# A change to a kernel

A Trainium2 kernel in Tile. Each change is traced through the code before it is run; then its result is given, and at the end why.

## The inputs

From the reference program:

~~~python
D_MODEL = 1024
BATCH = 1
SEQ = 256
DEPTH = 2
N_A = (DEPTH + 1) // 2
N_B = DEPTH // 2
HEAD_DIM = 64
A_GROUPS = 3
A_HEADS_PER_GROUP = 5
A_HEADS = A_GROUPS * A_HEADS_PER_GROUP
A_WIDTH = A_HEADS * HEAD_DIM
DILATED_PATTERNS = ((128, 1), (512, 4), (2048, 16))
QUERY_BLOCK = 128
ROT_DIM = HEAD_DIM // 4
ROPE_THETA = 500000.0
NEG_INF = -1e30
CHUNK = 128
GMLP_HALF = 2 * D_MODEL
GMLP_GROUPS = 8
N_EXPERT_GROUPS = 4
EXPERTS_PER_GROUP = 4
N_EXPERTS = N_EXPERT_GROUPS * EXPERTS_PER_GROUP
TOP_K_INNER = 2
D_EXPERT = 256
EPS = 1e-6
kernel_name = "hybrid_dilated_attn_gmlp_hmoe_encoder"
_drawn_inputs = setup_inputs
def setup_inputs(seed: int = 0) -> dict:
    key = jax.random.key(seed)
    ks = jax.random.split(key, 24)
    f32 = jnp.float32
    def nrm(k, shape, fan_in, s=1.0):
        return jax.random.normal(k, shape, f32) * (s * fan_in ** -0.5)
    def gain(k, shape):
        return 1.0 + 0.02 * jax.random.normal(k, shape, f32)
    D = D_MODEL
    return {
        "x": jax.random.normal(ks[0], (BATCH, SEQ, D), f32),
        "c": jax.random.normal(ks[1], (BATCH, D), f32),
        "norm_mix": gain(ks[2], (DEPTH, D)),
        "norm_ffn": gain(ks[3], (DEPTH, D)),
        "w_ada": nrm(ks[4], (DEPTH, D, 6 * D), D, 0.5),
        "b_ada": 0.01 * jax.random.normal(ks[5], (DEPTH, 6 * D), f32),
        "a_w_qkv": nrm(ks[6], (N_A, D, 3 * A_WIDTH), D),
        "a_w_o": nrm(ks[7], (N_A, A_WIDTH, D), A_WIDTH),
        "b_w_in": nrm(ks[8], (N_B, D, 2 * GMLP_HALF), D),
        "b_v_gain": gain(ks[9], (N_B, GMLP_HALF)),
        "b_w_s": nrm(ks[10], (N_B, GMLP_GROUPS, CHUNK, CHUNK), CHUNK),
        "b_b_s": 1.0 + 0.01 * jax.random.normal(ks[11], (N_B, GMLP_GROUPS, CHUNK), f32),
        "b_w_o": nrm(ks[12], (N_B, GMLP_HALF, D), GMLP_HALF),
        "r_w_group": nrm(ks[13], (DEPTH, D, N_EXPERT_GROUPS), D),
        "r_b_group": 0.01 * jax.random.normal(ks[14], (DEPTH, N_EXPERT_GROUPS), f32),
        "r_w_expert": nrm(ks[15], (DEPTH, N_EXPERT_GROUPS, D, EXPERTS_PER_GROUP), D),
        "r_b_expert": 0.01 * jax.random.normal(ks[16], (DEPTH, N_EXPERT_GROUPS, EXPERTS_PER_GROUP), f32),
        "e_w_gate": nrm(ks[17], (DEPTH, N_EXPERTS, D, D_EXPERT), D),
        "e_w_up": nrm(ks[18], (DEPTH, N_EXPERTS, D, D_EXPERT), D),
        "e_w_down": nrm(ks[19], (DEPTH, N_EXPERTS, D_EXPERT, D), D_EXPERT),
        "final_norm": gain(ks[20], (D,)),
    }
def setup_inputs(seed=0):
    import zlib
    import numpy as np
    out = dict(_drawn_inputs(seed))
    spreads = {}
    factors = {'norm_mix': 4.728,
     'norm_ffn': 3.771,
     'b_ada': 2.864,
     'b_v_gain': 8.0,
     'b_b_s': 8.0,
     'r_b_group': 5.013,
     'r_b_expert': 8.0,
     'final_norm': 2.951}
    for name, (base, spread) in spreads.items():
        noise = np.random.default_rng([zlib.crc32(name.encode()), seed]).standard_normal(out[name].shape)
        drawn = base * np.exp(spread * noise) if base else spread * noise
        out[name] = __import__('jax').numpy.asarray(drawn.astype(out[name].dtype))
    for name, factor in factors.items():
        out[name] = (out[name] * factor).astype(out[name].dtype)
    return out
~~~

## The kernel

This version passes the check below. Parts that the changes do not touch are left out, as marked.

~~~python
from contextlib import ExitStack
import concourse.bass as bass
import concourse.tile as tile
from concourse import mybir
from concourse._compat import with_exitstack
F32 = mybir.dt.float32
F32R = mybir.dt.float32r
BF16 = mybir.dt.bfloat16
I32 = mybir.dt.int32
U32 = mybir.dt.uint32
AF = mybir.ActivationFunctionType
OP = mybir.AluOpType
AX = mybir.AxisListType
PSUM = bass.MemoryType.PSUM
P = 128
D = 1024
T = 256
DC = D // P
NB = T // P
NH = 15
HD = 64
NE = 16
CAP = 32
SL = 2 * CAP
NEG = -1e30
EPS = 1e-6
W8, W4, K1 = 18, 8, 8
W2 = 8
F_Y = (4, 0, 0, 0)
RG = 0
I_LN = 1
W3 = 2
QA = 1
A_B = ((3, 0, 0, 0), (0, 0, 0, 0))
A_C = (1, 4, 6)
LB = 0
A_G = (1, 2, 1, 1, 1)
A_J = (1, 2, 3, 4, 5, 6, 7)
A_V, A_S, A_O = (3, 4, 6, 7), (0, 1, 1, 1, 1, 1, 1, 1, 1, 1, 1, 1, 1), (0, 0, 0, 1, 1, 1, 1, 1)
A_E = ((0, 0, 0, 0, 0, 0, 0, 0), (0, 0, 0, 0, 0, 0, 0, 0))
ON_PE = (tuple(range(12, 24)), tuple(range(0, 8)))
C_ID, C_IOTA, C_I16, C_G16, C_COS, C_SIN, C_FOLD, C_N = 0, 128, 160, 176, 192, 208, 224, 256
K_B, K_NORM, K_VG, K_C, K_S, K_N = 0, 96, 128, 144, 152, 160
@with_exitstack
def encoder(ctx: ExitStack, tc: tile.TileContext, a: dict, out: bass.AP, dbg=None):
    nc = tc.nc
    ctx.enter_context(tc.manual_schedule())
    const = ctx.enter_context(tc.tile_pool(name="const", bufs=1))
    w8 = ctx.enter_context(tc.tile_pool(name="w8", bufs=W8))
    w4 = ctx.enter_context(tc.tile_pool(name="w4", bufs=W4))
    k1 = ctx.enter_context(tc.tile_pool(name="k1", bufs=K1))
    sm = ctx.enter_context(tc.tile_pool(name="sm", bufs=3))
    ps = ctx.enter_context(tc.tile_pool(name="ps", bufs=1, space=PSUM))
    def big(name, shape=(P, 2048), dt=F32):
        return w8.tile(list(shape), dt, name=name, tag="w8")
    def mid(name, shape=(P, D), dt=F32):
        return w4.tile(list(shape), dt, name=name, tag="w4")
    def small(name, shape=(P, T), dt=F32):
        return k1.tile(list(shape), dt, name=name, tag="k1")
    def warm(n):
        p = bank("warm")
        for _ in range(n):
            mm(p, zeros.to_broadcast([P, P]), zeros.to_broadcast([P, 512]), start=True, stop=True)
    def load(name, src, shape=(P, 2048)):
        t = big(name, shape)
        nc.sync.dma_start(t, src)
        return t
    def bank(name, shape=(P, 512)):
        return ps.tile(list(shape), F32, name=name, tag="b", bufs=4)
    def bank2(name, shape=(P, 1024)):
        return ps.tile(list(shape), F32, name=name, tag="s", bufs=2)
    mm = nc.tensor.matmul
    V, S, G = nc.vector, nc.scalar, nc.gpsimd
    def rows(src, n):
        return bass.AP(tensor=src.tensor, offset=src.offset, ap=[[0, P], [1, n]])
    X = [const.tile([P, D], F32, name=f"X{b}") for b in range(NB)]
    cact = const.tile([P, D], F32, name="cact")
    cz = const.tile([P, DC, 37], F32, name="cz")
    G.memset(cz, 0.0)
    cst = const.tile([P, C_N], F32, name="cst")
    cols = const.tile([P, K_N], F32, name="cols")
    nc.sync.dma_start(cols, a["cols"])
    nc.sync.dma_start(cst, a["cst"][:, 0:C_N])
    trif = small("trif", (P, P))
    nc.sync.dma_start(trif, a["cst"][:, C_N:C_N + P])
    for b in range(NB):
        nc.sync.dma_start(X[b], a["x"][b * P:(b + 1) * P, :])
    rb = const.tile([P, 48], F32, name="rb")
    ident = cst[:, C_ID:C_ID + P]
    iota = cst[:, C_IOTA:C_IOTA + CAP]
    junk = const.tile([P, 512], BF16, name="junk")
    nhalf = const.tile([P, 1], F32, name="nhalf")
    G.memset(nhalf, -0.5)
    tri = const.tile([P, P], BF16, name="tri")
    G.tensor_copy(tri, trif)
    ones = const.tile([P, 1], BF16, name="ones")
    G.memset(ones, 1.0)
    zeros = const.tile([P, 1], BF16, name="zeros")
    G.memset(zeros, 0.0)
    sg = [const.tile([P, NB, 2, SL], F32, name=f"sg{i}") for i in range(2)]
    for t in sg:
        G.memset(t, 0.0)
    sx = const.tile([P, NB, 2, SL], F32R, name="sx")
    G.memset(sx.bitcast(F32), 0.0)
    modc = [const.tile([P, 48], F32, name=f"modc{l}") for l in range(2)]
    GS = {}
    FN, fin = [], []
    ada_next = [0]
    gt = {}
    def ada_cols(l, i):
        if i < 8:
            return (i, 8 + i)
        if i < 12:
            return (16 + 2 * (i - 8), 17 + 2 * (i - 8))
        if i < 20:
            return (24 + i - 12, 32 + i - 12)
        return (40 + 2 * (i - 20), 41 + 2 * (i - 20))
    def gains(l, f, j0, j1):
        if (l, f) not in GS:
            GS[l, f] = (const.tile([P, DC], F32, name=f"G{l}{f}"), const.tile([P, DC], F32, name=f"B{l}{f}"))
        g, b = GS[l, f]
        sh, sc = (24, 32) if f else (0, 8)
        kb = K_B + 48 * l
        kn = K_NORM + 16 * l + 8 * f
        for j in [slice(j0, j1)]:
            o = lambda base: slice(base + j0, base + j1)
            V.tensor_tensor(g[:, j], modc[l][:, o(sc)], cols[:, o(kb + sc)], op=OP.add)
            V.scalar_tensor_tensor(g[:, j], g[:, j], 1.0, cols[:, o(kn)], op0=OP.add, op1=OP.mult)
            V.tensor_tensor(b[:, j], modc[l][:, o(sh)], cols[:, o(kb + sh)], op=OP.add)
    def row_gate(l, f):
        ada_upto(24 * l + (24 if f else 12))
        c0 = 40 if f else 16
        col = sm.tile([P, DC], F32, name="gcol")
        V.tensor_tensor(col, modc[l][:, c0:c0 + 8], cols[:, K_B + 48 * l + c0:K_B + 48 * l + c0 + 8], op=OP.add)
        g = mid("gt")
        row_of(g, col)
        gt[l, f] = g
    def row_of(out, col):
        for h in range(2):
            p = bank("pgt", (P, 4, P))
            for j in range(4):
                nc.tensor.transpose(p[:, j, :], col[:, 4 * h + j:4 * h + j + 1].to_broadcast([P, P]), ident)
            S.activation(out[:, h * 512:(h + 1) * 512], p.rearrange("p a b -> p (a b)"), AF.Copy)
    ada_wait = []
    def ada_load(n):
        for _ in range(n):
            l, i = divmod(ada_next[0], 24)
            ada_next[0] += 1
            ada_wait.append((l, i, load("wada", a["w_ada"][l, i])))
    def ada(n, ahead=0):
        for _ in range(n):
            if not ada_wait:
                ada_load(1)
            l, i, w = ada_wait.pop(0)
            if i in ON_PE[l]:
                ada_mm(l, i, w)
            else:
                ada_tile(l, i, w)
                if i == 19:
                    gains(l, 1, 0, 8)
        if ahead > len(ada_wait):
            ada_load(ahead - len(ada_wait))
    acc, rows_done = {}, []
    def ada_mm(l, i, w):
        i0, i1 = ON_PE[l][0], ON_PE[l][-1]
        if i == i0:
            acc[l] = bank("pada")
        e = 5 - (i - i0) // 2
        for q in range(4):
            k = 4 * (i % 2) + q
            mm(acc[l][q * 32:(q + 1) * 32, :], cz[:, k, e:e + 32], w[:, q * 512:(q + 1) * 512], start=(i == i0),
               stop=(i == i1), skip_group_check=True)
        if i == i1:
            t = mid("arow", (P, 512))
            S.activation(t, acc[l], AF.Copy)
            rows_done.append((l, i0 // 2, (i1 + 1 - i0) // 2, t))
    def ada_close():
        while rows_done:
            l, r0, n, t = rows_done.pop(0)
            p = bank("pcol", (P, 4, n))
            for q in range(4):
                mm(p[:, q, :], t[:, q * P:(q + 1) * P], cst[:, C_FOLD:C_FOLD + n], start=True, stop=True)
            V.tensor_copy(modc[l][:, 4 * r0:4 * (r0 + n)].rearrange("p (r q) -> p q r", q=4), p)
            gains(l, 0 if r0 == 0 else 1, 0, 8)
    def ada_tile(l, i, w):
        for h, c in enumerate(ada_cols(l, i)):
            V.scalar_tensor_tensor(w[:, h * D:(h + 1) * D], w[:, h * D:(h + 1) * D], 1.0, cact, op0=OP.mult, op1=OP.mult,
                                   accum_out=modc[l][:, c:c + 1])
    def ada_upto(n):
        while ada_next[0] - len(ada_wait) < n:
            ada(1)
        ada_close()
    def square(src, n, ss):
        S.activation(junk, src[:, n * 512:(n + 1) * 512], AF.Square, scale=1.0 / 32.0,
                     accum_out=ss[:, n:n + 1])
    def rstd(ss):
        V.scalar_tensor_tensor(ss[:, 2:3], ss[:, 0:1], EPS, ss[:, 1:2], op0=OP.add, op1=OP.add)
        r = sm.tile([P, 1], F32, name="rstd")
        G.tensor_tensor(r, ss[:, 2:3], nhalf, op=OP.pow)
        return r
    def sums():
        return [sm.tile([P, 3], F32, name="ss") for b in range(NB)]
    def turn_x(xT, b, h, eng):
        p = bank("ptr", (P, 4, P))
        for j in range(4):
            nc.tensor.transpose(p[:, j, :], X[b][:, (4 * h + j) * P:(4 * h + j + 1) * P], ident)
        o = xT[:, 4 * h:4 * h + 4, b * P:(b + 1) * P]
        if eng is S:
            S.activation(o, p, AF.Copy)
        else:
            eng.tensor_copy(o, p)
    def turn_all(squares=True):
        xT = big("xT", (P, DC, T))
        for h in range(2):
            for b in range(NB):
                turn_x(xT, b, h, V if h == squares else S)
                if squares and h == 0:
                    square(X[b], 1, fin[b])
        return xT, [rstd(fin[b]) for b in range(NB)]
    def row_scale(rs):
        p = bank("prs", (P, T))
        for b in range(NB):
            nc.tensor.transpose(p[:, b * P:(b + 1) * P], rs[b].to_broadcast([P, P]), ident)
        r = small("rsr")
        V.tensor_copy(r, p)
        return r
    def natural(x):
        return x.rearrange("p (m r) -> p r m", r=2)
    def parity(x):
        return x.rearrange("p (r m) -> p r m", r=2)
    def modulate(l, j, xT, rsr, hx, w, n, done=None):
        g, bb = GS[l, 0]
        t = small("hj")
        if l:
            V.scalar_tensor_tensor(t, xT[:, j, :], g[:, j:j + 1], rsr, op0=OP.mult, op1=OP.mult)
        else:
            V.scalar_tensor_tensor(parity(t), natural(xT[:, j, :]), g[:, j:j + 1], natural(rsr), op0=OP.mult,
                                   op1=OP.mult)
        fresh = not done
        if fresh:
            done = mid("whi", dt=F32R), mid("wlo", dt=F32R)
            S.activation(done[0][:, :n], w, AF.Copy)
        S.activation(hx[0][:, j, :], t, AF.Identity, bias=bb[:, j:j + 1])
        V.scalar_tensor_tensor(hx[1][:, j, :], t, bb[:, j:j + 1], hx[0][:, j, :].bitcast(F32), op0=OP.add,
                               op1=OP.subtract)
        if fresh:
            V.tensor_tensor(done[1][:, :n], w, done[0][:, :n].bitcast(F32), op=OP.subtract)
        return [done]
    def split(w, n, m=P):
        hi, lo = mid("whi", dt=F32R), mid("wlo", dt=F32R)
        S.activation(hi[:m, :n], w, AF.Copy)
        V.tensor_tensor(lo[:m, :n], w, hi[:m, :n].bitcast(F32), op=OP.subtract)
        return hi, lo
    def residual(y, g, b, n):
        sl = slice(n * 512, (n + 1) * 512)
        t = mid("rt", (P, 512))
        V.tensor_tensor(t, y[:, sl], g[:, sl], op=OP.mult)
        V.tensor_tensor(X[b][:, sl], X[b][:, sl], t, op=OP.add)
        if (b, n) == (0, 0):
            fin[:] = sums()
        if n == 0:
            square(X[b], n, fin[b])
    RT = {}
    def router_load(l):
        RT[l] = small("wr", (P, DC, 32))
        nc.sync.dma_start(RT[l], a["w_r"][l])
    def router_prep(l):
        ada_upto(24 * l + 20)
        g, bb = GS[l, 1]
        wr = RT[l]
        wg = const.tile([P, DC, 32], F32, name="wg", tag="wg", bufs=1)
        V.tensor_tensor(wg, wr, g[:, :, None].to_broadcast([P, DC, 32]), op=OP.mult)
        p = bank("plb", (P, 24))
        for k in range(DC):
            mm(p, bb[:, k:k + 1].to_broadcast([P, P]), wr[:, k, 0:24], start=(k == 0), stop=(k == 7))
        lb = sm.tile([P, 24], F32, name="lb", bufs=1)
        V.tensor_tensor(lb, p, rb[:, 24 * l:24 * l + 24], op=OP.add)
        RT[l] = (wg, lb)
    def three(x, w):
        return ((x[0], w[0]), (x[1], w[0]), (x[0], w[1]))
    WTS = {}
    def weights(l, p, part):
        w = WTS.setdefault((l, p), {})
        if part not in w and p < 8:
            w[part] = True
            if part < 2:
                for e in range(2):
                    w[e, part] = load("wgu", a["e_gu"][l, 2 * p + e, part])
            else:
                for e in range(2):
                    w[2, e] = load("wdn", a["e_dn"][l, 2 * p + e], (P, 2, D))
    def attention():
        csil = sm.tile([P, DC], F32, name="csil", bufs=1)
# ... lines 294 to 312 left out
        def acc(b, n):
            return pq[b, n][:, :480] if n < 2 else pk[b][:, (n - 2) * 512:(n - 2) * 512 + 480]
        def project(o, j, w):
            for b in range(NB):
                for i, (x_, w_) in enumerate(three(hx, w)):
                    for n in range(2):
                        mm(o(b, n), x_[:, j, b * P:(b + 1) * P], w_[:, n * 480:(n + 1) * 480],
                           start=(j == 0 and i == 0), stop=(j == 7 and i == 2))
        for j in range(DC):
            if j:
                wa[j] = load("wada", a["w_ada"][0, j])
            w = load("wqk", a["w_qk"][j], (P, 1920))
            if j:
                ada_tile(0, j, wa[j])
            gains(0, 0, j, j + 1)
            ws = modulate(0, j, xT, rsr, hx, w[:, 0:960], 960)
            ws.append(split(w[:, 960:1920], 960))
            for u in range(2):
                project(lambda b, n: acc(b, 2 * u + n), j, ws[u])
        ada_next[0] = DC
        wv = {0: load("wv", a["w_v"][0], (P, 2, 960))}
        vs = {0: split(wv[0][:, 0, :], 960)}
        QK = [big("QK", (P, 30, HD)) for b in range(NB)]
# ... lines 336 to 344 left out
        VV = big("VV", (P, NB, 960))
        QT = [big("QT", (P, 8, T)) for _ in range(2)]
        def rope(b):
            r1, r2 = QK[b][:, :, 0:8], QK[b][:, :, 8:16]
            cos = cst[:, None, C_COS + 8 * b:C_COS + 8 * b + 8].to_broadcast([P, 30, 8])
            sin = cst[:, None, C_SIN + 8 * b:C_SIN + 8 * b + 8].to_broadcast([P, 30, 8])
            t = mid("rope", (P, 4, 30, 8))
            V.tensor_tensor(t[:, 0], r1, cos, op=OP.mult)
            V.tensor_tensor(t[:, 1], r2, sin, op=OP.mult)
            V.tensor_tensor(t[:, 2], r2, cos, op=OP.mult)
            V.tensor_tensor(t[:, 3], r1, sin, op=OP.mult)
            V.tensor_tensor(r1, t[:, 0], t[:, 1], op=OP.subtract)
            V.tensor_tensor(r2, t[:, 2], t[:, 3], op=OP.add)
        def turn_qk(b, u):
            p = bank2("pT", (P, 8, P))
            for c in range(8):
                w = P if c < 7 else HD
                src = QK[b].rearrange("p h d -> p (h d)")[:, u * 960 + c * P:u * 960 + c * P + w]
                nc.tensor.transpose(p[:w, c, :], src, ident)
            sl = slice(b * P, (b + 1) * P)
            S.activation(QT[u][:, 0:7, sl], p[:, 0:7, :], AF.Copy)
            V.tensor_copy(QT[u][:HD, 7, sl], p[:HD, 7, :])
        pav, PT, prob, tot = {}, {}, {}, {}
        mask = []
        def score(s):
            h, qb = divmod(s, 2)
            p = bank2("pS")
            own = slice(qb * P, (qb + 1) * P)
            for g, (c0, keys) in enumerate(((128, slice(0, T)), (512, own), (384, own))):
                i = 3 * h + g
                r = slice((i % 2) * HD, (i % 2) * HD + HD)
                mm(p[:, c0:c0 + keys.stop - keys.start], QT[0][r, i // 2, own], QT[1][r, i // 2, keys],
                   start=True, stop=True)
            return p
        def soften(s, p):
            e = mid("prob", (P, 512))
            mn = sm.tile([P, 1], F32, name="mn")
            V.tensor_tensor_reduce(e, p[:, 128:640], mask[0][:, s % 2, :], -0.125, -NEG, OP.add, OP.min, mn)
            tot[s] = sm.tile([P, 1], F32, name="tot")
            S.activation(e, e, AF.Exp, bias=mn, scale=-1.0, accum_out=tot[s])
            prob[s] = e
        def normalise(s):
            ri = sm.tile([P, 1], F32, name="ri")
            V.reciprocal(ri, tot.pop(s))
            V.tensor_scalar_mul(prob[s], prob[s], ri)
        def turn(s):
            h, qb = divmod(s, 2)
            if qb == 0:
                PT[h] = PT[h - 1] if h % 2 else big("PT", (P, 2, 4, T))
            e = prob.pop(s)
            p = bank("pP", (P, 4, P))
            for c in range(4):
                nc.tensor.transpose(p[:, c, :], e[:, c * P:(c + 1) * P], ident)
            S.activation(PT[h][:, h % 2, :, qb * P:(qb + 1) * P], p, AF.Copy)
        def values(h):
            for g in range(3):
                i = 3 * h + g
                c = i // 2
                if i % 2 == 0:
                    pav[c] = bank("pav", (P, T))
                r = slice((i % 2) * HD, (i % 2) * HD + HD)
                for kb in range(NB):
                    v = VV[:, kb, i * HD:(i + 1) * HD]
                    if g == 0:
                        mm(pav[c][r, :], v, PT[h][:, h % 2, kb, :], start=(kb == 0), stop=(kb == NB - 1),
                           skip_group_check=True)
                    else:
                        own = slice(kb * P, (kb + 1) * P)
                        mm(pav[c][r, own], v, PT[h][:, h % 2, 4 - g, own], start=(kb == 0), stop=True,
                           skip_group_check=True)
                if i % 2 == 1 or i == NH - 1:
                    w = P if i % 2 else HD
                    S.activation(natural(ox[0][:w, c, :]), parity(pav[c][:w, :]), AF.Copy)
                    V.tensor_tensor(natural(ox[1][:w, c, :]), parity(pav[c][:w, :]),
                                    natural(ox[0][:w, c, :].bitcast(F32)), op=OP.subtract)
        for j in range(DC):
            if j + 1 < DC:
                if (j + 1) % 2 == 0:
                    wv[j + 1] = load("wv", a["w_v"][(j + 1) // 2], (P, 2, 960))
                if j == 5:
                    mask.append(load("mask", a["mask"], (P, NB, 512)))
                vs[j + 1] = split(wv[(j + 1) // 2 * 2][:, (j + 1) % 2, :], 960)
            else:
                soften(0, score(0))
            project(lambda b, n: pv[b, n][:, :480], j, vs.pop(j))
            if j < 2:
                rope(j)
            elif 3 <= j < 7:
                turn_qk((j - 3) % 2, (j - 3) // 2)
            if j in A_V:
                ada(1)
            if j == 7:
                ada(0, 3)
        router_load(0)
        nc.sync.dma_start(rb, rows(a["rb"], 48))
        for b in range(NB):
            for n in range(2):
                o = VV[:, b, n * 480:(n + 1) * 480]
                if n:
                    V.tensor_copy(o, pv[b, n][:, :480])
                else:
                    S.activation(o, pv[b, n][:, :480], AF.Copy)
        ox = (big("ohi", (P, 8, T), F32R), big("olo", (P, 8, T), F32R))
        wo = {}
        def load_wo(i):
            if i < 3:
                wo[i] = load("wo", a["w_o"][2 * i * P:(2 * i + 2) * P, :].rearrange("(k p) d -> p k d", p=P), (P, 2, D))
            else:
                wo[i] = big("wo", (P, 2, D))
                nc.sync.dma_start(wo[i][:, 0, :], a["w_o"][6 * P:7 * P, :])
                nc.sync.dma_start(wo[i][:HD, 1, :], a["w_o"][7 * P:7 * P + HD, :])
        def split_wo(c):
            m = P if c < 7 else HD
            return split(wo[c // 2][:m, c % 2, :], D, m)
        y, ws = [], {}
        def project_out(c):
            m = P if c < 7 else HD
            for d in (c, c + 1, c + 2):
                if d < 8 and d not in ws:
                    if d % 2 == 0 and d // 2 not in wo:
                        load_wo(d // 2)
                    ws[d] = split_wo(d)
            if c < 6:
                for b in range(NB):
                    proj_out(y, b, ox, ws[c], c, m, c == 0, False)
        for s in range(1, 13):
            if s < 10:
                p = score(s)
            if A_S[s]:
                ada(1, 3)
            if 2 <= s < 12:
                turn(s - 2)
            if 1 <= s < 11:
                normalise(s - 1)
            if s < 10:
                soften(s, p)
            if s >= 4 and s % 2 == 0:
                values((s - 4) // 2)
            if s in (6, 8):
                load_wo(s // 2 - 3)
            if s == 8:
                ws[0] = split_wo(0)
            if s >= 10:
                if s == 10:
                    y += [bank2("y") for b in range(NB)]
                project_out(s - 10)
        for c in range(3, 8):
            project_out(c)
            ada(A_O[c], 3 if c < 7 else 0)
            if c == 3:
                ada_close()
            if c == 4:
                row_gate(0, 0)
                weights(0, 0, 0)
                weights(0, 0, 1)
            if c == 6:
                router_prep(0)
                weights(0, 0, 2)
            if c == 7:
                ada_load(3 - len(ada_wait))
                weights(0, 1, 0)
                weights(0, 1, 1)
                ada_load(LB)
        for n in range(2):
            for b in range(NB):
                for c in (6, 7):
                    proj_out(y, b, ox, ws[c], c, P if c < 7 else HD, False, c == 7, (n,))
                residual(y[b], gt[0, 0], b, n)
    def proj_out(y, b, x, w, c, m, first, last, ns=(0, 1)):
        for i, (x_, w_) in enumerate(three(x, w)):
            for n in ns:
                mm(y[b][:, n * 512:(n + 1) * 512], x_[:m, c, b * P:(b + 1) * P], w_[:m, n * 512:(n + 1) * 512],
                   start=(first and i == 0), stop=(last and i == 2))
    IN, INS = {}, {}
    def in_load(j):
        if j not in IN:
            IN[j] = load("win", a["w_in"][j])
    def in_split(j, u):
        if (j, u) not in INS:
            INS[j, u] = split(IN[j][:, u * D:(u + 1) * D], D)
        return INS[j, u]
    def gating():
        xT, rs = turn_all(False)
        rsr = row_scale(rs)
        warm(W2)
        hx = (big("hhi", (P, DC, T), F32R), big("hlo", (P, DC, T), F32R))
        pq = {(b, n): bank("pq") for b in range(NB) for n in range(2)}
        pk = [bank2("pk") for b in range(NB)]
        def acc(b, n):
            return pq[b, n] if n < 2 else pk[b][:, (n - 2) * 512:(n - 1) * 512]
        win, ws = {}, {}
        def fetch_load(t):
            if t < 8 and t not in win:
                win[t] = load("win", a["w_in"][8 + t])
        def fetch(i):
            if i < 16:
                t = i // 2
                fetch_load(t)
                ws[i] = split(win[t][:, (i % 2) * D:(i % 2 + 1) * D], D)
        wo, wos = {}, {}
        def fetch_o(c):
            if c < 16:
                if c % 2 == 0:
                    wo[c // 2] = load("bwo", a["b_wo"][c // 2], (P, 2, D))
                wos[c] = split(wo[c // 2][:, c % 2, :], D)
        for j in range(DC):
            if j + 1 < DC:
                in_load(j + 1)
            if j == 6:
                fetch_load(0)
            if j == 7:
                fetch_load(1)
            if j in A_J:
                ada(1)
            wj = modulate(1, j, xT, rsr, hx, IN[j][:, 0:D], D, INS.get((j, 0)))
            wj.append(in_split(j, 1))
            for u in range(2):
                for b in range(NB):
                    for i, (x_, w_) in enumerate(three(hx, wj[u])):
                        for n in range(2):
                            mm(acc(b, 2 * u + n), x_[:, j, b * P:(b + 1) * P], w_[:, n * 512:(n + 1) * 512],
                               start=(j == 0 and i == 0), stop=(j == 7 and i == 2))
        vv = [big("vv") for b in range(NB)]
        gx = ([big("ghi", (P, 8, T), F32R) for _ in range(2)], [big("glo", (P, 8, T), F32R) for _ in range(2)])
        st = [sm.tile([P, 4, 6], F32, name="bst") for b in range(NB)]
        fetch(0)
        fetch(1)
        for n in range(4):
            for b in range(NB):
                S.activation(vv[b][:, n * 512:(n + 1) * 512], acc(b, n), AF.Gelu)
                V.bn_stats(st[b][:, n, :], vv[b][:, n * 512:(n + 1) * 512])
        def layer_norm():
            mv = [sm.tile([P, 2], F32, name="bmv") for b in range(NB)]
            r = [sm.tile([P, 2], F32, name="lrs") for b in range(NB)]
            for b in range(NB):
                V.bn_aggr(mv[b], st[b].rearrange("p a b -> p (a b)"))
                V.tensor_scalar_add(r[b][:, 0:1], mv[b][:, 1:2], EPS)
                G.tensor_tensor(r[b][:, 1:2], r[b][:, 0:1], nhalf, op=OP.pow)
            for b in range(NB):
                V.tensor_scalar(vv[b], vv[b], mv[b][:, 0:1], r[b][:, 1:2], op0=OP.subtract, op1=OP.mult)
        ada(A_G[0])
        wb = big("wb", (P, 2, 8, P))
        wsb, bsb = wb[:, 0], wb[:, 1]
        nc.sync.dma_start(wsb, a["w_s"])
        row_of(bsb.rearrange("p a b -> p (a b)"), cols[:, K_S:K_S + 8])
        uT = {}
        held = []
        def gate_split():
            while held:
                c, tf = held.pop(0)
                hi = gx[0][c // 8][:, c % 8, :]
                S.activation(hi, tf, AF.Copy)
                V.tensor_tensor(gx[1][c // 8][:, c % 8, :], tf, hi.bitcast(F32), op=OP.subtract)
        def gate_chunk(c):
            gate_split()
            p = bank("pvs", (P, T))
            for b in range(NB):
                mm(p[:, b * P:(b + 1) * P], vv[b][:, c * P:(c + 1) * P], wsb[:, c // 2, :], start=True, stop=True)
            t = small("gch", (P, NB, P))
            V.scalar_tensor_tensor(t, p.rearrange("p (b q) -> p b q", b=NB), cols[:, K_VG + c:K_VG + c + 1],
                                   bsb[:, c // 2:c // 2 + 1, :].to_broadcast([P, NB, P]), op0=OP.mult, op1=OP.add)
            tf = t.rearrange("p b q -> p (b q)")
            V.tensor_tensor(tf, tf, uT[c // 4][:, c % 4, :], op=OP.mult)
            held.append((c, tf))
        for n in range(4):
            pu = [bank("pu", (P, 2, T)) for _ in range(2)]
            for q in range(4):
# ... lines 612 to 618 left out
                for k in range(2):
                    kc = 2 * q + k
                    for f in range(4):
                        for u, (x_, w_) in enumerate(three(hx, w)):
                            mm(pu[f // 2][:, f % 2, :], w_[:, k * 512 + f * P:k * 512 + (f + 1) * P], x_[:, kc, :],
                               start=(kc == 0 and u == 0 and f % 2 == 0), stop=(kc == 7 and u == 2),
                               skip_group_check=True)
                if n > 0:
                    gate_chunk(4 * (n - 1) + q)
                if A_G[1 + n] > q // 2 and q % 2 == QA:
                    ada(1)
            uT[n] = mid("uT", (P, 4, T))
            for u in range(2):
                S.activation(uT[n][:, 2 * u:2 * u + 2, :], pu[u], AF.Gelu)
        y = [bank2("y") for b in range(NB)]
        for c in range(16):
# ... lines 635 to 643 left out
            if c in A_C:
                ada(min(1, 48 + len(ada_wait) - ada_next[0]))
            if c == 9:
                row_gate(1, 0)
# ... lines 648 to 658 left out
    def experts(l):
# ... lines 660 to 678 left out
        L = sm.tile([P, NB, 24], F32, name="L", bufs=1)
        for b in range(NB):
            mm(pt[:, b, :], lt[:, b * P:(b + 1) * P], cst[:, C_FOLD:C_FOLD + 32], start=True, stop=True)
        ada(A_B[l][0])
        y = [bank2("y") for b in range(NB)]
        fills = [(b, n) for b in range(NB) for n in range(2)]
        def fill(k):
            for _ in range(k):
                b, n = fills.pop(0)
                sl = slice(n * 512, (n + 1) * 512)
                mm(y[b][:, sl], ident, X[b][:, sl], start=True, stop=False, skip_group_check=True)
        def gate_at(i):
            if l == 1 and RG == i:
                row_gate(l, 1)
        fill(F_Y[0])
# ... lines 694 to 696 left out
        m8 = sm.tile([P, 2, NB, 8], F32, name="m8", bufs=1)
        i8 = sm.tile([P, 2, NB, 8], U32, name="i8", bufs=1)
# ... lines 699 to 704 left out
        ls = sm.tile([P, NB, NE], F32, name="ls", bufs=1)
# ... lines 706 to 711 left out
        oh = sm.tile([P, 2, NB, NE], F32, name="oh", bufs=1)
        for k in range(2):
            V.tensor_tensor(oh[:, k], i16, i8[:, 1, :, k:k + 1].to_broadcast([P, NB, NE]), op=OP.is_equal)
        a16 = sm.tile([P, NB, NE], BF16, name="a16", bufs=1)
# ... lines 716 to 724 left out
        rk = sm.tile([P, NB, NE], F32, name="rk", bufs=1)
# ... lines 726 to 732 left out
        mb = sm.tile([P, NB, 8], F32, name="mb", bufs=1)
        V.tensor_reduce(mb, pc.rearrange("p b (q e) -> p b q e", e=2), axis=AX.X, op=OP.max)
        z = sm.tile([P, NB, 5], F32, name="z", bufs=1)
# ... lines 736 to 738 left out
        dn = sm.tile([P, 2, NB], F32, name="dn", bufs=1)
# ... lines 740 to 746 left out
        gf = sm.tile([P, NB, NE], F32, name="gate", bufs=1)
        V.tensor_tensor(gf, oh[:, 0], oh[:, 1], op=OP.add)
        def weigh(p):
            t = sg[p % 2]
            es = slice(2 * p, 2 * p + 2)
            for b in range(NB):
                G.tensor_tensor(t[:, b, :, b * CAP:(b + 1) * CAP], sel[:, b, es, :].bitcast(F32),
                                gf[:, b, es, None].to_broadcast([P, 2, CAP]), op=OP.mult)
            return t
        mc = sm.tile([P, 2, 8], F32, name="mc", bufs=1)
        V.tensor_tensor(mc[:, 0, :], mb[:, 0, :], mb[:, 1, :], op=OP.max)
        nx = sm.tile([P, 8], I32, name="nx", bufs=1)
# ... lines 759 to 762 left out
        def gather(o, d0, d1):
            pg = {}
            for xi, x_ in enumerate((xhi, xlo)):
                for d in range(d0, d1):
                    if d % 4 == 0 and xi == 0:
                        xeT[o, d // 4] = big("xeT", (P, 4, 8, SL))
                    if xi == 0:
                        pg[d] = bank("pg", (P, 8, SL))
                    for b in range(NB):
                        mm(pg[d][:, :, b * CAP:(b + 1) * CAP], x_[:, b, d * P:(d + 1) * P],
                           sel[:, b, 8 * o:8 * o + 8, :], start=(b == 0 and xi == 0), stop=(xi == 1),
                           skip_group_check=True)
            for d in range(d0, d1):
                t = xeT[o, d // 4][:, d % 4]
                if d % (2 if o or l else 4):
                    S.activation(t, pg[d], AF.Identity, bias=bb[:, d:d + 1], scale=g[:, d:d + 1])
                else:
                    V.tensor_scalar(t, pg[d], g[:, d:d + 1], bb[:, d:d + 1], op0=OP.mult, op1=OP.add)
        def gate_up(p, o, x):
            n = 512 // len(o)
            for i, t in enumerate(o):
                for k in range(DC):
                    for e in range(2):
                        c = (k % 4) * 512 + i * n
                        mm(t[e * SL:(e + 1) * SL, 0:n], x(k, e), WTS[l, p][e, k // 4][:, c:c + n],
                           start=(k == 0), stop=(k == 7), skip_group_check=True)
        def slots(src, t=None):
            t = bank("pst", (P, T)) if t is None else t[:, 0:T]
            for b in range(NB):
                nc.tensor.transpose(t[:, b * P:(b + 1) * P], src[:, b].rearrange("p e c -> p (e c)"), ident)
            gs_ = sm.tile([P, 1], F32, name="gs", bufs=4)
            S.activation(junk[:, :T], t, AF.Copy, accum_out=gs_)
            st = small("ST", dt=F32R)
            V.tensor_scalar(st, t, 0.0, None, op0=OP.is_gt)
            return gs_, st
        def activate(gate, up, gs_):
            s = small("silu")
            S.activation(s, gate, AF.Silu)
            V.scalar_tensor_tensor(s, up, gs_, s, op0=OP.mult, op1=OP.mult)
            return s
        def turn(s, t=None):
            t = bank("pat", (P, 2, P)) if t is None else t[:, 0:T].rearrange("p (f q) -> p f q", f=2)
            for f in range(2):
                nc.tensor.transpose(t[:, f, :], s[:, f * P:(f + 1) * P], ident)
            o = small("atT", (P, 2, P))
            V.tensor_copy(o, t)
            return o
        def down(p, at, ts=(None, None), Y=None, last=False):
            hi, lo, w = Y or (mid("yhi", dt=F32R), mid("ylo", dt=F32R), mid("yw"))
            for n in range(2):
                t = bank("pd") if ts[n] is None else ts[n]
                for f in range(2):
                    for e in range(2):
                        mm(t[e * SL:(e + 1) * SL, :], at[:, f, e * SL:(e + 1) * SL],
                           WTS[l, p][2, e][:, f, n * 512:(n + 1) * 512], start=(f == 0), stop=(f == 1),
                           skip_group_check=True)
                sl = slice(n * 512, (n + 1) * 512)
                V.tensor_tensor(w[:, sl], t, gt[l, 1][:, sl], op=OP.mult)
                if not last or n == 0:
                    S.activation(hi[:, sl], w[:, sl], AF.Copy)
                if not last:
                    V.tensor_tensor(lo[:, sl], w[:, sl], hi[:, sl].bitcast(F32), op=OP.subtract)
            if last:
                sl = slice(0, 512)
                V.tensor_tensor(lo[:, sl], w[:, sl], hi[:, sl].bitcast(F32), op=OP.subtract)
            return hi, lo, w
        def scatter(st, Y, first, last, bs=(0, 1), ns=(0, 1)):
            for b in bs:
                for xi in range(2):
                    for n in ns:
                        mm(y[b][:, n * 512:(n + 1) * 512], st[:, b * P:(b + 1) * P],
                           Y[xi][:, n * 512:(n + 1) * 512], start=(first and xi == 0),
                           stop=(last and xi == 1), skip_group_check=True)
        def extra(p):
            v = nc.values_load(nx[0:1, p:p + 1], min_val=0, max_val=3)
            with tc.If(v > 0):
                rx = sm.tile([P, NB, 2], F32, name="rx", bufs=1)
                V.tensor_copy(rx, rk[:, :, 2 * p:2 * p + 2])
                with tc.For_i(0, v, 1):
                    V.tensor_scalar_add(rx, rx, -float(CAP))
                    gx = small("gx", (P, NB, 2, SL))
                    for b in range(NB):
                        V.tensor_tensor(sx[:, b, :, b * CAP:(b + 1) * CAP], iota[:, None, :].to_broadcast([P, 2, CAP]),
                                        rx[:, b, :, None].to_broadcast([P, 2, CAP]), op=OP.is_equal)
                    for b in range(NB):
                        V.tensor_tensor(gx[:, b], sx[:, b].bitcast(F32),
                                        gf[:, b, 2 * p:2 * p + 2, None].to_broadcast([P, 2, SL]), op=OP.mult)
                    sxf = sx.rearrange("p b e c -> p b (e c)")
                    xr = mid("xr")
                    tx = [bank("px") for _ in range(3)]
                    for n in range(2):
                        t = tx[n]
                        for b in range(NB):
                            for xi, x_ in enumerate((xhi, xlo)):
                                mm(t, sxf[:, b, :], x_[:, b, n * 512:(n + 1) * 512], start=(b == 0 and xi == 0),
                                   stop=(b == 1 and xi == 1))
                        if n:
                            V.tensor_copy(xr[:, n * 512:(n + 1) * 512], t)
                        else:
                            S.activation(xr[:, n * 512:(n + 1) * 512], t, AF.Copy)
                    Y = mid("yhi", dt=F32R), mid("ylo", dt=F32R), mid("yw")
                    xe = Y[2].rearrange("p (d s) -> p d s", d=DC)
                    for h in range(2):
                        t = tx[2 - 2 * h].rearrange("p (a b) -> p a b", a=4)
                        for j in range(4):
                            nc.tensor.transpose(t[:, j, :], xr[:, (4 * h + j) * P:(4 * h + j + 1) * P], ident)
                        for j in range(4):
                            d = 4 * h + j
                            if h:
                                V.tensor_scalar(xe[:, d, :], t[:, j, :], g[:, d:d + 1], bb[:, d:d + 1],
                                                op0=OP.mult, op1=OP.add)
                            else:
                                S.activation(xe[:, d, :], t[:, j, :], AF.Identity, bias=bb[:, d:d + 1],
                                             scale=g[:, d:d + 1])
                    gs_, st = slots(gx, tx[1])
                    gate_up(p, (tx[2], tx[0]), lambda k, e: xe[:, k, e * SL:(e + 1) * SL])
                    Y = down(p, turn(activate(tx[2][:, 0:T], tx[0][:, 0:T], gs_), tx[1]), (tx[0], tx[2]), Y)
                    for n in range(2):
                        scatter(st, Y, False, False, ns=(n,))
        weights(l, 0, 0)
        weights(l, 0, 1)
        weights(l, 0, 2)
        weights(l, 1, 0)
        weights(l, 1, 1)
        gather(0, 0, 4)
        fill(F_Y[2])
        gate_at(2)
        ada(A_B[l][1])
        gather(0, 4, 6)
        fill(F_Y[3])
        gate_at(3)
        ada(A_B[l][2])
        gather(0, 6, 8)
        fill(len(fills))
        nxt = slots(weigh(0))
        sgn = weigh(1)
        ada(A_B[l][3])
        prev = None
        for p in range(8):
            gs_, st = nxt
            pgu[p] = bank("pgu")
            gate_up(p, [pgu[p]], lambda k, e: xeT[p // 4, k // 4][:, k % 4, 2 * (p % 4) + e, :])
            weights(l, p + 1, 2)
            if p > 3:
                weights(l, p + 2, 0)
            if l == 1 and p == 7:
                FN.append(load("fn", rows(a["fn"], D), (P, D)))
            if p == 0 and l == 0:
                ada_close()
                row_gate(l, 1)
            extra(p)
            weights(l, p + 2, 0)
            weights(l, p + 2, 1)
            act = activate(pgu[p][:, 0:T], pgu[p][:, T:2 * T], gs_)
            if p + 1 < 8:
                nxt = slots(sgn)
                if p + 2 < 8:
                    sgn = weigh(p + 2)
            if p < 4:
                gather(1, 2 * p, 2 * p + 2)
            ada(A_E[l][p])
            if prev:
                scatter(*prev, False, False, (0,))
            at = turn(act)
            if prev:
                scatter(*prev, False, False, (1,))
            prev = (st, down(p, at, last=p == 7))
        if l == 0:
            in_load(0)
            ada_load(1)
            in_split(0, 0)
        st, Y = prev
        for b in range(NB):
            s = st[:, b * P:(b + 1) * P]
            mm(y[b][:, 0:512], s, Y[0][:, 0:512], start=False, stop=False, skip_group_check=True)
            mm(y[b][:, 512:D], s.bitcast(F32), Y[2][:, 512:D], start=False, stop=True,
               skip_group_check=True)
            mm(y[b][:, 0:512], s, Y[1][:, 0:512], start=False, stop=True, skip_group_check=True)
        (store if l else refresh)(y)
    def refresh(y):
        fin[:] = sums()
        for b in range(NB):
            for n in range(2):
                sl = slice(n * 512, (n + 1) * 512)
                V.tensor_copy(X[b][:, sl], y[b][:, sl])
                square(X[b], n, fin[b])
    def store(y):
        ss = sums()
        z = big("z", (P, NB, D))
        junk2 = mid("junk", dt=BF16)
        for b in range(NB):
            S.activation(junk2, y[b], AF.Square, scale=1.0 / 32.0, accum_out=ss[b][:, 0:1])
        r = [sm.tile([P, 1], F32, name="rstd") for b in range(NB)]
        for b in range(NB):
            V.tensor_scalar_add(ss[b][:, 1:2], ss[b][:, 0:1], EPS)
            G.tensor_tensor(r[b], ss[b][:, 1:2], nhalf, op=OP.pow)
            V.tensor_tensor(z[:, b, :], y[b], FN[0], op=OP.mult)
        for b in range(NB):
            for n in range(2):
                sl = slice(n * 512, (n + 1) * 512)
                o = mid("o", (P, 512))
                if b:
                    V.tensor_scalar_mul(o, z[:, b, sl], r[b])
                else:
                    S.activation(o, z[:, b, sl], AF.Copy, scale=r[b])
                (nc.scalar if n else nc.sync).dma_start(out[b * P:(b + 1) * P, sl], o)
    attention()
    if dbg: dbg("X_attn", X)
    experts(0)
    if dbg: dbg("X_moe0", X)
    gating()
    if dbg: dbg("X_gate", X)
    experts(1)
def _layout(np, i):
    f = lambda n: np.asarray(i[n])
    ada = f("w_ada").transpose(0, 2, 1).reshape(2, 6, DC, P, D)
    tiles = []
    for s in (0, 3):
        tiles.append(np.stack([ada[:, s], ada[:, s + 1]], axis=3))
        tiles.append(ada[:, s + 2].reshape(2, 4, 2, P, D).transpose(0, 1, 3, 2, 4))
    w_ada = np.concatenate(tiles, axis=1).reshape(2, 24, P, 2 * D)
    w_row = f("w_ada").reshape(2, 2, 4, P, 12, 512).transpose(0, 4, 1, 3, 2, 5).reshape(2, 24, P, 2 * D)
    for l in range(2):
        w_ada[l, ON_PE[l]] = w_row[l, ON_PE[l]]
    perm = [g * 5 + h for h in range(5) for g in range(3)]
    qkv = f("a_w_qkv")[0].reshape(D, 3, NH, HD)[:, :, perm, :].reshape(DC, P, 3, NH * HD)
    w_qk = qkv[:, :, 0:2].reshape(DC, P, 2 * NH * HD)
    w_v = qkv[:, :, 2].reshape(4, 2, P, NH * HD).transpose(0, 2, 1, 3)
    w_o = f("a_w_o")[0].reshape(NH, HD, D)[perm].reshape(NH * HD, D)
    w_in = f("b_w_in")[0]
    w_u = w_in[:, :2 * D].reshape(2, 4, P, 4, 512).transpose(3, 0, 2, 1, 4).reshape(8, P, 2 * D)
    w_in = np.concatenate([w_in[:, 2 * D:].reshape(8, P, 2 * D), w_u], axis=0)
    w_s = f("b_w_s")[0].transpose(2, 0, 1)
    b_wo = f("b_w_o")[0].reshape(8, 2, P, D).transpose(0, 2, 1, 3)
    gu = np.stack([f("e_w_gate"), f("e_w_up")], axis=3).reshape(2, NE, 2, 4, P, 512)
    e_gu = gu.transpose(0, 1, 2, 4, 3, 5).reshape(2, NE, 2, P, 2048)
    e_dn = f("e_w_down").reshape(2, NE, 2, P, D).transpose(0, 1, 3, 2, 4).reshape(2, NE, P, 2048)
    w_r = np.zeros((2, P, DC, 32), np.float32)
    w_r[..., 0:4] = f("r_w_group").reshape(2, DC, P, 4).transpose(0, 2, 1, 3)
    w_r[..., 8:24] = f("r_w_expert").transpose(0, 2, 1, 3).reshape(2, DC, P, 16).transpose(0, 2, 1, 3)
    rb = np.concatenate([f("r_b_group"), np.full((2, 4), NEG, np.float32), f("r_b_expert").reshape(2, 16)],
                        axis=1).reshape(1, 48)
    col = lambda v, n: v.reshape(n, P).T
    cols = np.concatenate([col(f("b_ada").reshape(-1), 96)]
                          + [col(f(n)[l], DC) for l in range(2) for n in ("norm_mix", "norm_ffn")]
                          + [col(f("b_v_gain")[0], 16), col(f("c")[0], DC),
                             col(f("b_b_s").reshape(-1), 8)], axis=1)
    cst = np.zeros((P, C_N + P), np.float32)
    cst[:, C_ID:C_ID + P] = np.eye(P)
    k = np.arange(P)
    cst[:, C_N:C_N + P] = k[:, None] <= k[None, :]
# ... lines 1014 to 1030 left out
def kernel(**inputs):
    import numpy as np
    import concourse.bacc as bacc
    from concourse.bass_utils import run_bass_kernel_spmd
    arrays = _layout(np, inputs)
    nc = bacc.Bacc("TRN2", target_bir_lowering=False, num_devices=1)
    a = {n: nc.dram_tensor(n, v.shape, F32, kind="ExternalInput").ap() for n, v in arrays.items()}
    out = nc.dram_tensor("out", (T, D), F32, kind="ExternalOutput").ap()
    with tile.TileContext(nc) as tc:
        encoder(tc, a, out)
    r = run_bass_kernel_spmd(nc, [arrays], core_ids=[0])
    return r.results[0]["out"].reshape(1, T, D)
~~~

## The check

Each version is built for the chip and then run in the instruction-level simulator with its race detector on. The run must end, and the outputs must be finite and agree with the reference within bounds. A version can fail by a data race, a semaphore race, a deadlock, NaN or inf, wrong values, a read of memory that it has not written, or a refusal by the build. The simulator fills memory that was never written with NaN and refuses most reads of bytes that still belong to an earlier tile. Tile gives a tile its slot at its first write; tiles of one tag take their slots in the order in which the code first writes them, while other ready work may be reordered; a deadlock over slots is found when the kernel is built.

## Change 1, to the kernel above

~~~diff
--- before.py
+++ after.py
@@ -31,14 +31,14 @@
 I_LN = 1
 W3 = 2
 QA = 1
-A_B = ((3, 0, 0, 0), (0, 0, 0, 0))
+A_B = ((0, 0, 0, 0), (0, 0, 0, 0))
 A_C = (1, 4, 6)
-LB = 0
 A_G = (1, 2, 1, 1, 1)
 A_J = (1, 2, 3, 4, 5, 6, 7)
-A_V, A_S, A_O = (3, 4, 6, 7), (0, 1, 1, 1, 1, 1, 1, 1, 1, 1, 1, 1, 1), (0, 0, 0, 1, 1, 1, 1, 1)
-A_E = ((0, 0, 0, 0, 0, 0, 0, 0), (0, 0, 0, 0, 0, 0, 0, 0))
-ON_PE = (tuple(range(12, 24)), tuple(range(0, 8)))
+A_V, A_S, A_O = (3, 4, 6, 7), (0, 1, 1, 1, 1, 1, 1, 1, 1, 0, 0, 0, 0), (0, 0, 0, 1, 0, 1, 1, 1)
+A_L = (0, 1, 0, 0, 2, 2, 0, 0)
+A_E = ((2, 1, 1, 0, 0, 2, 2, 0), (0, 0, 0, 0, 0, 0, 0, 0))
+ON_PE = (tuple(range(12, 20)), ())
 C_ID, C_IOTA, C_I16, C_G16, C_COS, C_SIN, C_FOLD, C_N = 0, 128, 160, 176, 192, 208, 224, 256
 K_B, K_NORM, K_VG, K_C, K_S, K_N = 0, 96, 128, 144, 152, 160
 @with_exitstack
@@ -156,8 +156,9 @@
                 ada_mm(l, i, w)
             else:
                 ada_tile(l, i, w)
-                if i == 19:
-                    gains(l, 1, 0, 8)
+                if i == 19 or (l, i) == (1, 7):
+                    gains(l, int(i == 19), 0, 8)
+        ahead = min(ahead, 24 - ada_next[0] + len(ada_wait))
         if ahead > len(ada_wait):
             ada_load(ahead - len(ada_wait))
     acc, rows_done = {}, []
@@ -484,6 +485,8 @@
                 load_wo(s // 2 - 3)
             if s == 8:
                 ws[0] = split_wo(0)
+            if s == 9:
+                ada_close()
             if s >= 10:
                 if s == 10:
                     y += [bank2("y") for b in range(NB)]
@@ -491,8 +494,6 @@
         for c in range(3, 8):
             project_out(c)
             ada(A_O[c], 3 if c < 7 else 0)
-            if c == 3:
-                ada_close()
             if c == 4:
                 row_gate(0, 0)
                 weights(0, 0, 0)
@@ -501,10 +502,9 @@
                 router_prep(0)
                 weights(0, 0, 2)
             if c == 7:
-                ada_load(3 - len(ada_wait))
                 weights(0, 1, 0)
                 weights(0, 1, 1)
-                ada_load(LB)
+                ada_load(3)
         for n in range(2):
             for b in range(NB):
                 for c in (6, 7):
@@ -899,6 +899,9 @@
         ada(A_B[l][3])
         prev = None
         for p in range(8):
+            ada(A_E[l][p])
+            if l == 0:
+                ada_load(A_L[p])
             gs_, st = nxt
             pgu[p] = bank("pgu")
             gate_up(p, [pgu[p]], lambda k, e: xeT[p // 4, k // 4][:, k % 4, 2 * (p % 4) + e, :])
@@ -920,7 +923,6 @@
                     sgn = weigh(p + 2)
             if p < 4:
                 gather(1, 2 * p, 2 * p + 2)
-            ada(A_E[l][p])
             if prev:
                 scatter(*prev, False, False, (0,))
             at = turn(act)
~~~

### Trace

1. The hunks, in order.
   - Constants: `A_B[0][0]` 3 to 0; `LB` removed; `A_S[9..12]` and `A_O[4]` become 0; new `A_L`; `A_E[0] = (2,1,1,0,0,2,2,0)`; `ON_PE = (12..19, ())`.
   - `ada`: `gains` is also called after tile (1,7); `ahead` is clamped to layer 0's remaining tiles.
   - `ada_close()` moves from c == 3 to s == 9 (tags "b" and "w4").
   - c == 7: `ada_load(3)` comes after the two `weights` calls (tag "w8").
   - `experts`: `ada(A_E[l][p])` moves to the top of the p loop, followed by `ada_load(A_L[p])` when l == 0 (tag "w8").

2. Does layout stay consistent with `ON_PE`? `w_ada[l, ON_PE[l]] = w_row[l, ON_PE[l]]` copies rows 12..19 for l = 0. For l = 1 the index is an empty sequence, which selects zero rows on both sides, so nothing is copied. Tiles 0..7 of layer 1 keep the column layout that `ada_tile` reads. This closes.

3. Is the shorter accumulation group right? i0 = 12 and i1 = 19. `e = 5 - (i - i0) // 2` runs 5,5,4,4,3,3,2,2, so four rows are filled. `start=(i == i0)` covers each of four quadrants once and `stop` falls on 19. `rows_done` gets (0, 6, 4, t). `ada_close` writes `modc[0][:, 24:40]` and calls `gains(0, 1, 0, 8)`, which reads 24..39. Tiles 20..23 go through `ada_tile` to columns 40..47 by `ada_cols`. The counts agree.

4. Tile schedule by hand. Tiles 0..7 have run by the end of the first loop, 8..11 run at j = 3, 4, 6, 7, and `ada(0, 3)` loads 12, 13, 14. Steps s = 1..8 process 12..19; afterwards 20, 21, 22 wait and `ada_next` is 23. At c = 3 tile 20 is processed and 23 loaded (clamp: 24 - 23 + 2 = 3). c = 5, 6, 7 process 21, 22, 23 with clamps 2 and 1. At c = 7 `ada_load(3)` loads layer 1 tiles 0, 1, 2. `row_gate(0, 0)` needs 12 done and finds 21; `router_prep(0)` needs 20 and finds 23. Both orders hold.

5. Does the earlier close overfill "b" or "w4"? At s = 9 `pav[4]` is open (opened in `values(2)`, closed in `values(3)`); `pada` was copied out at s = 8. `pcol` therefore has a slot among four. In "w4" at s = 9 the live tiles are two `prob`, `arow` and the pair `ws[0]`, five of eight. At s = 10 they are `prob[9]` and three pairs, seven. No excess.

6. Layer 1 first half: tiles 0, 1 at p = 0, tile 2 at p = 1, tile 3 at p = 2, tiles 4, 5 at p = 5 and 6, 7 at p = 6. Tile (1,7) calls `gains(1, 0, 0, 8)`, which reads `modc[1][:, 0:16]`, all written by `ada_tile` by then. `gating` reads `GS[1, 0]` later. At the end `ada_load(1)` loads tile 8, where the old schedule also stood (12 + 5 + 3 tiles done). This is sound.

7. Does "w8", 18 slots, hold the new loads? `xhi` and `xlo` are allocated in left-out lines. They are indexed `x_[:, b, d * P:...]` as 4-byte operands over NB by D, 8 KiB each. The pools w8 (144 KiB), w4 (32 KiB), k1 (8 KiB) and the printed const tiles (about 20 KiB) leave no room for 16 KiB elsewhere within the roughly 208 KiB that the Trainium skill (SBUF) gives as usable, so they are counted in "w8".

8. The old code, as a test of the count. Entering p = 2: `xhi`, `xlo` 2; `xeT` three; wgu of pairs 2 and 3, 8; wdn of pair 2, 2; total 15. wdn of pair 3 makes 17; after `extra(2)` four wgu leave and four arrive; `xeT[1, 1]` makes 18. Entering p = 4: 2 + 2 `xeT` + 8 wgu + 2 wdn = 14; wdn 5 makes 16; `if p > 3: weights(l, p + 2, 0)` makes 18. The old code fills the pool exactly and never exceeds it, which supports the count.

9. The new code, p = 0 to 3. Before the loop: 10 weights, 3 ada, `xhi`, `xlo`, two `xeT`: 17. p = 0: `ada(2)` gives 15, wdn 1 gives 17, the wgu exchange keeps 17, `xeT[1, 0]` gives 18, `down` gives 16. p = 1: `ada(1)` 15, `ada_load(1)` 16, wdn 2 18, exchange 18, `down` 16. p = 2: `ada(1)` 15, wdn 3 17, `xeT[1, 1]` 18, `down` 16. p = 3: `gate_up` ends both `xeT[0, *]`, 14; wdn 4 16; `down` 14. All fit, with nothing to spare.

10. p = 4. `ada(0)` consumes nothing; `ada_load(2)` loads tiles 4 and 5: 16. `weights(l, 5, 2)` loads two wdn: 18. Then, before `extra(4)`, `weights(l, 6, 0)` asks for two more: 20 against 18.

11. Can any of the 18 be freed before that load? Tiles 4 and 5 are consumed by `ada(2)` at p = 5. wgu of pair 4 is still read by `gate_up(p, (tx[2], tx[0]), ...)` inside `extra(4)`, after the load in the code. wdn 4 is read in `extra(4)` and in `down` after it. wgu and wdn of pair 5 belong to the next trip. `xeT[1, 0]` and `xeT[1, 1]` serve p = 4..7, and `xhi`, `xlo` serve every `extra`. None can be released first.

12. Could the load simply slip behind `extra(4)`? `extra` is a `tc.If` holding a `For_i`, a unit with which outside instructions do not interleave, and the kernel uses `tc.manual_schedule()`. The load stands before that unit on the sync queue and its slot is released only by reads inside or after the unit. How far the builder may move the whole unit ahead of a waiting load is not shown; in code order this is a cycle. The same excess returns at p = 5, where `A_L[5] = 2`: 14 + 2 + 2 + 2 = 20.

13. Weighing. Arithmetic, layout, accumulation group and tile order of the change hold. The one fault is the slot count at p = 4: two ada tiles parked across `weights(l, p + 2, 0)` take the slots which that early load had used exactly. The forecast is a deadlock over "w8" found when the kernel is built; the residual doubt is the hidden allocation of `xhi`/`xlo` and the builder's freedom to move the `If`.

Verdict before the run: it deadlocks (chance of passing: 27 in 100).

### Result

The version deadlocked.

~~~text
DeadlockException: Deadlock detected!
Tile wgu_2410 (needed by I-2411, InstDMACopy from kernel.py::66) is waiting for a slot of tag 'w8' of pool 'w8' (bufs=18); all of that tag's slots are held by wada_2385, wada_2387, wdn_2182, wdn_2184, wdn_2406, wdn_2408, wgu_2100, wgu_2102, wgu_2104, wgu_2106, wgu_2321, wgu_2323, wgu_2325, wgu_2327, xeT_1681, xeT_2120, xhi_1347, xlo_1348.
If the tiles on a line above must be live at the same time, raise bufs= for their tag or give some of them another tag.
  line 1041, in kernel: with tile.TileContext(nc) as tc:
~~~

## Why change 1 failed

Another version passed the same check. Against the failing version:

~~~diff
--- before.py
+++ after.py
@@ -906,7 +906,7 @@
             pgu[p] = bank("pgu")
             gate_up(p, [pgu[p]], lambda k, e: xeT[p // 4, k // 4][:, k % 4, 2 * (p % 4) + e, :])
             weights(l, p + 1, 2)
-            if p > 3:
+            if p > 3 and l:
                 weights(l, p + 2, 0)
             if l == 1 and p == 7:
                 FN.append(load("fn", rows(a["fn"], D), (P, D)))
~~~

The rule is in the message: no slot of tag `w8` (bufs=18) was free for `wgu_2410`.

In `experts(0)` at p = 4, `ada_load(A_L[p])` first writes two `wada` tiles, which only `ada(A_E[l][p])` at p = 5 consumes. `weights(l, p + 1, 2)` adds two `wdn`. The holders are then 2 `wada`, 4 `wdn` (pairs 4 and 5), 8 `wgu` (pairs 4 and 5), 2 `xeT`, `xhi` and `xlo`: 18, exactly the message's list. Next `if p > 3: weights(l, p + 2, 0)` asks for a `wgu`, likely of pair 6. Pair 4's `wgu` tiles are last read by `gate_up` inside `extra(4)`, written after that load; the other holders are needed there or later too. So the slot waits on work behind it.

Before the change no `wada` was parked there: 14 on entry, plus two `wdn` and two `wgu`, made exactly 18.

The repair, `if p > 3 and l:`, drops the early load in layer 0. The `weights(l, p + 2, 0)` after `extra(p)` then fetches the pair once pair p's four `wgu` can be released. Layer 1 keeps the early load, where `A_E[1]` is all zero and nothing is parked. This cures the excess; the peak at p = 4 and p = 5 is 18.

On a chip. The build stops while the instructions are being ordered, so no program exists and nothing reaches a chip.

The trace in hindsight. The forecast was right, and by the real cause. Steps 10 and 11 decided it: 14 + 2 + 2 = 18, then two more, with no holder releasable first. The message's list matches that count holder by holder.

One side number in step 6 is false: "12 + 5 + 3 tiles done". The old schedule had done 8 + 4 + 12 + 5 + 3 = 32 tiles, which is layer 1 tile 8 next; the conclusion stands.

Step 7 rested on left-out lines for `xhi` and `xlo`; the message confirms both in `w8`. Step 12 left open whether the builder would move the `If` ahead; the result shows it did not escape. The second excess step 12 names, at p = 5, was never reached (not run); the passing version does not have it.

To carry over. When a change parks prefetched tiles in a pool shared with other prefetches, recount the holders at each later load of that tag, above all at an early load placed before the readers that release its slots.
